# A change to a kernel

A Trainium2 kernel in raw Bass. Each change is traced through the code before it is run; then its result is given, and at the end why.

## The inputs

From the reference program:

~~~python
D_MODEL = 1024
BATCH = 1
SEQ = 1024
DEPTH = 1
DEC_BATCH = 8
DEC_SEQ = 8
PAST_LEN = 2048
PAGE_SIZE = 128
HEAD_DIM = 64
MIX_WIDTH = D_MODEL
RET_HEADS = MIX_WIDTH // 2 // HEAD_DIM
SWA_HEADS = MIX_WIDTH // 2 // HEAD_DIM
SWA_KV_HEADS = 2
SWA_GROUP = SWA_HEADS // SWA_KV_HEADS
WINDOW = 128
SWA_BLOCK = WINDOW
RET_CHUNK = 128
D_FF = ((8 * D_MODEL // 3 + 127) // 128) * 128
RET_W = RET_HEADS * HEAD_DIM
SWA_W = SWA_HEADS * HEAD_DIM
KV_W = SWA_KV_HEADS * HEAD_DIM
IN_COLS = 4 * RET_W + SWA_W + 2 * KV_W
LN_EPS = 1e-5
GN_EPS = 1e-5
DN_ALPHA = (2.0 * DEPTH) ** 0.25
DN_BETA = (8.0 * DEPTH) ** -0.25
kernel_name = "hymba_retention_swa_sink_macaron_deepnorm_step"
_drawn_inputs = setup_inputs
def setup_inputs(seed: int = 0) -> dict:
    key = jax.random.key(seed)
    ks = jax.random.split(key, 18)
    n = lambda i, shape: jax.random.normal(ks[i], shape, jnp.float32)
    return {
        "x_prompt": n(0, (BATCH, SEQ, D_MODEL)),
        "x_sample": n(1, (DEC_BATCH, DEC_SEQ, D_MODEL)),
        "state_ret": 0.5 * n(2, (DEPTH, DEC_BATCH, RET_HEADS, HEAD_DIM, HEAD_DIM)),
        "cache_swa_k": n(3, (DEPTH, DEC_BATCH, WINDOW, SWA_KV_HEADS, HEAD_DIM)),
        "cache_swa_v": n(4, (DEPTH, DEC_BATCH, WINDOW, SWA_KV_HEADS, HEAD_DIM)),
        "ln_gain": 1.0 + 0.02 * n(5, (DEPTH, 3, D_MODEL)),
        "ln_bias": 0.02 * n(6, (DEPTH, 3, D_MODEL)),
        "w_in": n(7, (DEPTH, D_MODEL, IN_COLS)) * D_MODEL ** -0.5,
        "ret_gn_w": 1.0 + 0.02 * n(8, (DEPTH, RET_W)),
        "swa_sinks": 0.5 * n(9, (DEPTH, SWA_HEADS)),
        "w_out": n(10, (DEPTH, MIX_WIDTH, D_MODEL)) * (MIX_WIDTH ** -0.5 * DN_BETA),
        "ffn1_gate": n(11, (DEPTH, D_MODEL, D_FF)) * D_MODEL ** -0.5,
        "ffn1_up": n(12, (DEPTH, D_MODEL, D_FF)) * D_MODEL ** -0.5,
        "ffn1_down": n(13, (DEPTH, D_FF, D_MODEL)) * (D_FF ** -0.5 * DN_BETA),
        "ffn2_gate": n(14, (DEPTH, D_MODEL, D_FF)) * D_MODEL ** -0.5,
        "ffn2_up": n(15, (DEPTH, D_MODEL, D_FF)) * D_MODEL ** -0.5,
        "ffn2_down": n(16, (DEPTH, D_FF, D_MODEL)) * (D_FF ** -0.5 * DN_BETA),
    }
def setup_inputs(seed=0):
    import zlib
    import numpy as np
    out = dict(_drawn_inputs(seed))
    spreads = {}
    factors = {'ret_gn_w': 8.0, 'swa_sinks': 7.676}
    for name, (base, spread) in spreads.items():
        noise = np.random.default_rng([zlib.crc32(name.encode()), seed]).standard_normal(out[name].shape)
        drawn = base * np.exp(spread * noise) if base else spread * noise
        out[name] = __import__('jax').numpy.asarray(drawn.astype(out[name].dtype))
    for name, factor in factors.items():
        out[name] = (out[name] * factor).astype(out[name].dtype)
    return out
~~~

## The kernel

This version passes the check below. Parts that the changes do not touch are left out, as marked.

~~~python
from contextlib import ExitStack
from types import SimpleNamespace
import numpy as np
import concourse.bass as bass
from concourse import mybir
F32 = mybir.dt.float32
F32R = mybir.dt.float32r
ACT = mybir.ActivationFunctionType
ALU = mybir.AluOpType
AX = mybir.AxisListType
P = 128
D_MODEL = 1024
# ... lines 13 to 15 left out
SEQ = 1024
DEC_BATCH, DEC_SEQ = 8, 8
DEC = DEC_BATCH * DEC_SEQ
# ... lines 19 to 23 left out
WINDOW = 128
BLOCKS = SEQ // P
# ... lines 26 to 35 left out
    def put(self, name, shape, dtype=F32):
        t = self.nc.alloc_sbuf_tensor_at(name, shape, dtype, offset=self.at)
        self.at += -(-int(np.prod(shape[1:])) * 4 // 32) * 32
        return t
# ... lines 40 to 44 left out
def load_stage(core, x_in, small_in, small, ones_mean, ones_head, eps, acc, xh, xl):
    sem = lambda n: core.semaphore("load_" + n)
# ... lines 47 to 64 left out
    def scalar(act, c):
        a, b = CHUNKS[c]
        act.wait_ge(x_loaded[c], 16)
        act.activation(xh[:, :, a:b], acc[:, :, a:b], ACT.Copy).then_inc(hi_done, 1)
# ... lines 69 to 77 left out
def ffn_stage(core, tag, at, w_in, acc, xh, xl, x_ready, acc_ready, room=None):
# ... lines 79 to 89 left out
    sem = lambda n: core.semaphore(tag + n)
# ... lines 91 to 120 left out
    def round_part(act, f, s, j):
        act.wait_ge(staged[j], 16 * f + 16)
        act.activation(w_hi[s][j][:, :, :].rearrange("p k n -> p (k n)"), stage[:, j, :],
                       ACT.Copy).then_inc(hi_done, 1)
# ... lines 125 to 127 left out
    def scalar(act):
# ... lines 129 to 133 left out
        def round_h(f, s, c):
            a, b = CHUNKS[c]
            act.wait_ge(pair_free, 2 + 3 * f + c + 1)
            act.activation(h_hi[s][:, a:b], h_full[:, c, 0:b - a], ACT.Copy).then_inc(h_hi_done, 1)
# ... lines 138 to 246 left out
def norm_stage(core, tag, at, scale, acc, gain, bias, ones_mean, eps, xh=None, xl=None, rescale=None,
# ... lines 248 to 251 left out
    sem = lambda n: core.semaphore(tag + n)
# ... lines 253 to 316 left out
    def scalar(act):
# ... lines 318 to 331 left out
        def affine_and_round(c):
# ... lines 333 to 338 left out
            if xh is not None:
                act.wait_ge(affine, c + 1)
                act.activation(xh[:, :, a:b], acc[:, :, a:b], ACT.Copy).then_inc(hi_done, 1)
# ... lines 342 to 375 left out
TOKEN_TILES = BLOCKS + 1
TURN_BATCHES = [(0, 3), (3, 6), (6, 9)]
def tile_tokens(n):
    return (P * n, P * n + P) if n < BLOCKS else (SEQ, TOK)
def retention_projection_stage(core, at, w_in, w_small, xh, xl, ident, q_t, k_t, gate_t, k_tok, v_tok,
# ... lines 381 to 389 left out
    sem = lambda n: core.semaphore(tag + n)
    proj_ps, turn_ps = core.banks[0:4], core.banks[4:7]
# ... lines 392 to 395 left out
    turned = sem("turned")
# ... lines 397 to 408 left out
    def round_tile(act, t, j):
        act.wait_ge(staged[j % 2], 32 * t + 16 * (j // 2) + 16)
        act.activation(w_hi[j % 2][:, :], stage[:, j % 2, :], ACT.Copy).then_inc(hi_done, 1)
# ... lines 412 to 414 left out
    def scalar(act):
        def evacuate(t, j):
            if j == K:
                act.wait_ge(turned, 6 * t + 3)
                act.wait_ge(k_copied, 3 + 3 * t)
            if j == V:
                act.wait_ge(turned, 6 * t + 6)
            for c, (a, b) in enumerate(CHUNKS):
                act.wait_ge(proj_done, 3 + 12 * t + 3 * j + c + 1)
                ps = proj_ps[(3 * j + c) % 4][:, 0:b - a]
                if j == Q:
                    out, func = q_t[:, bass.ds(t, 1), a:b].rearrange("p o n -> p (o n)"), ACT.Copy
                elif j == K:
                    out, func = k_turn[:, a:b], ACT.Copy
                elif j == V:
                    out, func = v_turn[:, a:b], ACT.Copy
# ... lines 431 to 446 left out
    def gpsimd_early(pool):
        pool.sem_inc(k_copied, 3)
        split(pool, 0, 0)
        pool.memset(k_tok[:, BLOCKS, :], 0.0).then_inc(zeroed, 1)
        pool.memset(v_tok[:, BLOCKS, :], 0.0).then_inc(zeroed, 1)
# ... lines 452 to 464 left out
    def tensor(pe):
        pe.sem_inc(turned, 6)
# ... lines 467 to 474 left out
        def turn(t, src, j):
            pe.wait_ge(proj_free, 4 + 12 * t + 3 * j + 3)
            for n, (u0, u1) in enumerate(TURN_BATCHES):
                pe.wait_ge(turn_free, 6 * t + 3 * (j - K) + n + 1)
                for u in range(u0, u1):
                    a, b = tile_tokens(u)
                    mm = pe.transpose(turn_ps[n][0:b - a, P * (u - u0):P * (u - u0) + P],
                                      src[:, a:b], ident[:, :])
                mm.then_inc(turned, 1)
# ... lines 484 to 492 left out
    def vector(dve):
        dve.sem_inc(turn_free, 3)
        dve.wait_ge(zeroed, 2)
        def step(t):
            for j in (K, V):
                for n, (u0, u1) in enumerate(TURN_BATCHES):
                    dve.wait_ge(turned, 6 + 6 * t + 3 * (j - K) + n + 1)
                    heads = bass.ds(t * P, P)
                    for u in range(u0, u1):
                        rows = P if u < BLOCKS else DEC
                        ps = turn_ps[n][0:rows, P * (u - u0):P * (u - u0) + P]
                        if j == V:
                            i = dve.tensor_copy(v_tok[0:rows, u, heads], ps)
                        else:
                            decay = (k_decay if u < BLOCKS else k_decay_dec)[0:rows, bass.ds(2 * t, 2)]
                            i = dve.tensor_tensor(
                                k_tok[0:rows, u, heads].rearrange("p (h n) -> p h n", h=2),
                                ps.rearrange("p (h n) -> p h n", h=2),
                                decay.unsqueeze(2).to_broadcast([rows, 2, HD]), ALU.mult)
# ... lines 512 to 516 left out
def retention_stage(core, at, tables, g_chunk, g_dec, state_in, q_t, k_t, k_tok, v_tok, state_out,
# ... lines 518 to 530 left out
    LAST = BLOCKS
    sem = lambda n: core.semaphore(tag + n)
    score_ps, out_ps, kv_ps = [core.banks[0:2], core.banks[2:4]], core.banks[4:6], core.banks[6:8]
    tables_in, dec_in = sem("tables_in"), sem("dec_in")
    scored, masked, q_ready, kv_done, state_done, out_done, out_read, owned, stored, dec_state_done, \
        zeroed = map(sem, ("scored", "masked", "q_ready", "kv_done", "state_done", "out_done",
# ... lines 537 to 542 left out
    def sync(sp):
# ... lines 544 to 548 left out
        sp.wait_ge(state_done, PAIRS * BLOCKS)
        sp.dma_start(state_out, state[(BLOCKS - 1) % 2][:, :, :]).then_inc(stored, 16)
# ... lines 551 to 553 left out
    def gpsimd(pool):
        pool.wait_ge(tables_in, 80)
        for n in range(LAST + 1):
            a, b, w = tokens(n)
            if n >= 2:
                pool.wait_ge(out_done, n - 1)
            decay = q_decay if n < LAST else q_decay_dec
            pool.tensor_tensor(q_dec[n % 2][:, :, 0:w], q_t[:, :, a:b], decay[:, :, :],
                               ALU.mult).then_inc(q_ready, 1)
            if n == 0:
                for hd in range(HEADS):
                    pool.tensor_tensor(
                        v_own[:, hd, :, :],
                        v_tok[0:DEC, LAST, HD * hd:HD * hd + HD].unsqueeze(1).to_broadcast([DEC, DEC_BATCH, HD]),
                        own[0:DEC, :].unsqueeze(2).to_broadcast([DEC, DEC_BATCH, HD]),
                        ALU.mult).then_inc(owned, 1)
    def tensor(pe):
# ... lines 571 to 588 left out
        def output(n):
            a, b, w = tokens(n)
            pe.wait_ge(masked, 2 * n + 2)
            if n == LAST:
                pe.wait_ge(zeroed, 1)
            if n >= 1:
                pe.wait_ge(out_read, 2 * n)
            if 1 <= n < LAST:
                pe.wait_ge(state_done, PAIRS * n)
            pe.wait_ge(q_ready, n + 1)
            if n == LAST:
                pe.wait_ge(dec_in, 16)
            for h in range(2):
                d = slice(HD * h, HD * h + HD)
                for t in range(PAIRS):
                    mm = pe.matmul(out_ps[h][d, w * t:w * t + w], v_tok[:, n, head(t, h)],
                                   probs[n % 2][:, h, w * t:w * t + w], start=True, stop=n == 0)
                    if n == LAST:
                        for s in range(DEC_BATCH):
                            i = slice(DEC_SEQ * s, DEC_SEQ * s + DEC_SEQ)
                            mm = pe.matmul(out_ps[h][d, w * t + i.start:w * t + i.stop],
                                           state_dec[d, t, s, :], q_dec[n % 2][d, t, i],
                                           start=False, stop=s == DEC_BATCH - 1)
                    elif n >= 1:
                        mm = pe.matmul(out_ps[h][d, w * t:w * t + w], state[(n - 1) % 2][d, t, :],
                                       q_dec[n % 2][d, t, 0:w], start=False, stop=True)
            mm.then_inc(out_done, 1)
        pe.wait_ge(tables_in, 80)
        scores(0)
        for n in range(LAST + 1):
            if n < LAST:
                scores(n + 1)
                key_values(n)
            output(n)
        for t in range(PAIRS):
            if t < 2:
                pe.wait_ge(state_done, PAIRS * BLOCKS)
# ... lines 626 to 628 left out
            for h in range(2):
                mm = pe.matmul(kv_ps[t % 2][HD * h:HD * h + HD, :], k_tok[0:DEC, LAST, head(t, h)],
                               v_own[:, 2 * t + h, :, :].rearrange("p b e -> p (b e)"), start=True, stop=True)
            mm.then_inc(kv_done, 1)
    def vector(dve):
        dve.wait_ge(tables_in, 80)
        for n in range(LAST + 1):
            a, b, w = tokens(n)
            if n == LAST:
                dve.wait_ge(out_done, n - 1)
                dve.memset(probs[n % 2][DEC:P, :, :], 0.0).then_inc(zeroed, 1)
            for h in range(2):
                dve.wait_ge(scored, 2 * n + h + 1)
                if n >= 2:
                    dve.wait_ge(out_done, n - 1)
                table = (mask if n < LAST else mask_dec)[0:w, h, :, :].rearrange("p t i -> p (t i)")
                dve.tensor_tensor(probs[n % 2][0:w, h, 0:w * PAIRS], score_ps[n % 2][h][0:w, 0:w * PAIRS],
                                  table, ALU.mult).then_inc(masked, 1)
            if n == LAST:
                break
            dve.wait_ge(kv_done, n + 1)
            if n >= 2:
                dve.wait_ge(out_done, n)
# ... lines 652 to 659 left out
        dve.wait_ge(out_done, LAST + 1)
        for t in range(PAIRS):
            dve.wait_ge(kv_done, BLOCKS + t + 1)
# ... lines 663 to 665 left out
    def scalar(act):
        for n in range(LAST + 1):
            a, b, w = tokens(n)
            act.wait_ge(out_done, n + 1)
            act.wait_ge(q_ready, n + 1)
            for h in range(2):
                d = slice(HD * h, HD * h + HD)
                act.activation(q_t[d, :, a:b], out_ps[h][d, 0:w * PAIRS].rearrange("p (t i) -> p t i", i=w),
                               ACT.Copy).then_inc(out_read, 1)
    return SimpleNamespace(sync=sync, gpsimd=gpsimd, tensor=tensor, vector=vector, scalar=scalar)
def group_norm_stage(core, at, gn_sum, gn_spread, ones_head, eps, gn_w, o_t, gate_t, mix_hi, mix_lo):
# ... lines 677 to 682 left out
    sem = lambda n: core.semaphore(tag + n)
# ... lines 684 to 756 left out
    def scalar(act):
# ... lines 758 to 770 left out
        def round_mix(c):
            a, b = CHUNKS[c]
            act.wait_ge(gated, PAIRS * c + PAIRS)
            act.activation(mix_hi[:, 0:PAIRS, a:b], o_t[:, :, a:b], ACT.Copy).then_inc(hi_done, 1)
# ... lines 775 to 786 left out
def attention_projection_stage(core, at, w_in, xh, xl, ident, q_t, k_t, v_tok):
    tag = "ap_"
    m = Layout(core.nc, at)
    stage, w_hi, w_lo = weight_buffers(m, tag)
    v_turn = m.put(tag + "v_turn", [P, TOK])
    K, V = PAIRS, PAIRS + 1
    TILES = PAIRS + 2
    sem = lambda n: core.semaphore(tag + n)
    ps, turn_ps = core.banks[0:6], core.banks[6:8]
    staged = [sem(f"staged{s}") for s in range(2)]
    hi_done, lo_done = sem("hi_done"), sem("lo_done")
    proj_done = sem("proj_done")
    proj_free = sem("proj_free")
    turned, turn_free, zeroed = sem("turned"), sem("turn_free"), sem("zeroed")
    def sync(sp):
        for s in range(2):
            sp.dma_start(stage[:, s, :], w_in[s]).then_inc(staged[s], 16)
        with sp.Fori(1, TILES // 2) as i:
            for s in range(2):
                sp.wait_ge(lo_done, 2 * i + s - 1)
                sp.dma_start(stage[:, s, :], w_in[bass.ds(2 * i + s, 1), :, :].rearrange("a p n -> (a p) n")).then_inc(staged[s], 16)
    def scalar(act):
        act.sem_inc(proj_free, 6)
        def round_tile(i, s):
            act.wait_ge(staged[s], 16 * i + 16)
            act.activation(w_hi[s][:, :], stage[:, s, :], ACT.Copy).then_inc(hi_done, 1)
        def evacuate(tile, s, out):
            for c, (a, b) in enumerate(CHUNKS):
                act.wait_ge(proj_done, 3 + 3 * tile + c + 1)
                act.activation(out(a, b), ps[3 * s + c][:, 0:b - a], ACT.Copy).then_inc(proj_free, 1)
        round_tile(0, 0)
        with act.Fori(0, PAIRS // 2) as i:
            for s in range(2):
                act.wait_ge(proj_done, 3 + 6 * i + 3 * s)
                round_tile(i + s, 1 - s)
                evacuate(2 * i + s, s,
                         lambda a, b: q_t[:, bass.ds(2 * i + s, 1), a:b].rearrange("p o n -> p (o n)"))
        act.wait_ge(proj_done, 3 + 3 * K)
        round_tile(PAIRS // 2, 1)
        evacuate(K, 0, lambda a, b: k_t[:, a:b])
        evacuate(V, 1, lambda a, b: v_turn[:, a:b])
    def gpsimd(pool):
        pool.memset(v_tok[:, BLOCKS, :], 0.0).then_inc(zeroed, 1)
        with pool.Fori(0, TILES // 2) as i:
            for s in range(2):
                pool.wait_ge(hi_done, 2 * i + s + 1)
                pool.tensor_tensor(w_lo[s][:, :], stage[:, s, :], w_hi[s][:, :].bitcast(F32),
                                   ALU.subtract).then_inc(lo_done, 1)
    def tensor(pe):
        pe.sem_inc(proj_done, 3)
        with pe.Fori(0, TILES // 2) as i:
            for s in range(2):
                pe.wait_ge(lo_done, 2 * i + s + 1)
                for c, (a, b) in enumerate(CHUNKS):
                    pe.wait_ge(proj_free, 6 * i + 3 * s + c + 1)
                    project_tile(pe, ps[3 * s + c], w_hi[s], w_lo[s], xh, xl, a, b).then_inc(proj_done, 1)
        pe.wait_ge(proj_free, 6 + 3 * TILES)
        for n, (u0, u1) in enumerate(TURN_BATCHES):
            if n == 2:
                pe.wait_ge(turn_free, 1)
            for u in range(u0, u1):
                a, b = tile_tokens(u)
                mm = pe.transpose(turn_ps[n % 2][0:b - a, P * (u - u0):P * (u - u0) + P], v_turn[:, a:b],
                                  ident[:, :])
            mm.then_inc(turned, 1)
    def vector(dve):
        dve.wait_ge(zeroed, 1)
        for n, (u0, u1) in enumerate(TURN_BATCHES):
            dve.wait_ge(turned, n + 1)
            for u in range(u0, u1):
                rows = P if u < BLOCKS else DEC
                i = dve.tensor_copy(v_tok[0:rows, u, :], turn_ps[n % 2][0:rows, P * (u - u0):P * (u - u0) + P])
            i.then_inc(turn_free, 1)
    return SimpleNamespace(sync=sync, scalar=scalar, gpsimd=gpsimd, tensor=tensor, vector=vector)
def attention_stage(core, at, at_caches, tables, sinks, sinks_dec, caches, q_t, k_t, v_tok, ident,
                    mix_hi, mix_lo, outs):
    tag = "at_"
    m = Layout(core.nc, at)
    bias = m.put(tag + "bias", [P, KVH, GROUP, 2 * P])
    bias_dec = m.put(tag + "bias_dec", [P, KVH, 2, P + DEC])
    SLOTS = 3
    scores = [m.put(f"{tag}scores{i}", [P, GROUP * 2 * P]) for i in range(SLOTS)]
    turned = [m.put(f"{tag}turned{i}", [P, GROUP * P]) for i in range(2)]
    stats = [m.put(f"{tag}stats{i}", [P, 6, GROUP]) for i in range(SLOTS)]
    q_rows = m.put(tag + "q_rows", [P, DEC_BATCH, GROUP, DEC_SEQ])
    TOP, NEG, SUM, SINK, DEN, INV = range(6)
    mc = Layout(core.nc, at_caches)
    k_cache = mc.put(tag + "k_cache", [P, DEC_BATCH, WINDOW])
    v_cache = mc.put(tag + "v_cache", [P, DEC_BATCH, P])
    ITEMS = [(n, h) for n in range(BLOCKS + 1) for h in range(KVH)]
    LAST = len(ITEMS)
    KEYS = P + DEC
    sem = lambda n: core.semaphore(tag + n)
    score_ps, turn_ps, out_ps = [core.banks[0:2], core.banks[2:4]], core.banks[4:6], core.banks[6:8]
    tables_in, dec_in, scored, biased, maxed, topped, negated, sunk, exped, sink_exped, summed, inverted, \
        normed, turn_done, turn_read, out_done, hi_done, lo_done, stored, cached, q_ordered = map(sem, (
            "tables_in", "dec_in", "scored", "biased", "maxed", "topped", "negated", "sunk",
            "exped", "sink_exped", "summed", "inverted", "normed", "turn_done", "turn_read",
            "out_done", "hi_done", "lo_done", "stored", "cached", "q_ordered"))
    def shape(i):
        n, h = ITEMS[i]
        if n == BLOCKS:
            return 2, 0, KEYS
        return GROUP, (P if n == 0 else 0), 2 * P
    def scores_of(i):
        n, h = ITEMS[i]
        groups, k0, k1 = shape(i)
        width = KEYS if n == BLOCKS else 2 * P
        return scores[i % SLOTS][:, 0:groups * width].rearrange("p (g k) -> p g k", g=groups)[:, :, k0:k1]
    def per_group(i, what):
        return stats[i % SLOTS][:, what, 0:shape(i)[0]]
    def sinks_of(i):
        n, h = ITEMS[i]
        if n == BLOCKS:
            return sinks_dec[:, h:h + 1].to_broadcast([P, 2])
        return sinks[:, GROUP * h:GROUP * h + GROUP]
    def sync(sp):
        sp.dma_start(bias[:, :, :, :], tables["bias"]).then_inc(tables_in, 16)
        sp.dma_start(bias_dec[:, :, :, :], tables["bias_dec"]).then_inc(tables_in, 16)
        sp.dma_start(k_cache[:, :, :], caches["k"]).then_inc(dec_in, 16)
        sp.dma_start(v_cache[:, :, :], caches["v"]).then_inc(dec_in, 16)
        sp.dma_start(outs["k_prompt"], k_t[:, SEQ - WINDOW:SEQ]).then_inc(stored, 16)
        sp.dma_start(outs["v_prompt"], v_tok[:, BLOCKS - 1, :]).then_inc(stored, 16)
        sp.dma_start(outs["k_dec"][:, :, WINDOW - DEC_SEQ:WINDOW],
                     k_t[:, SEQ:TOK].rearrange("p (b i) -> p b i", i=DEC_SEQ)).then_inc(stored, 16)
        for s in range(DEC_BATCH):
            sp.dma_start(outs["v_dec"][s, WINDOW - DEC_SEQ:WINDOW, :],
                         v_tok[DEC_SEQ * s:DEC_SEQ * s + DEC_SEQ, BLOCKS, :]).then_inc(stored, 16)
        sp.wait_ge(dec_in, 32)
        sp.dma_start(outs["k_dec"][:, :, 0:WINDOW - DEC_SEQ], k_cache[:, :, DEC_SEQ:WINDOW]).then_inc(stored, 16)
        sp.dma_start(outs["v_dec"][:, 0:WINDOW - DEC_SEQ, :].rearrange("b k n -> k b n"),
                     v_cache[DEC_SEQ:WINDOW, :, :]).then_inc(stored, 16)
        sp.wait_ge(stored, 16 * (5 + DEC_BATCH))
    def tensor(pe):
        def score(i):
            n, h = ITEMS[i]
            d = slice(HD * h, HD * h + HD)
            if i >= 2:
                pe.wait_ge(biased, i - 1)
            if n == BLOCKS:
                pe.wait_ge(dec_in, 32)
                pe.wait_ge(q_ordered, GROUP)
                for s in range(DEC_BATCH):
                    rows = slice(32 * (s % 4), 32 * (s % 4) + 32)
                    half = KEYS * (s // 4)
                    q = q_rows[d, s, :, :].rearrange("p t i -> p (t i)")
                    pe.matmul(score_ps[i % 2][0][rows, half:half + P], q, k_cache[d, s, :], start=True, stop=True)
                    mm = pe.matmul(score_ps[i % 2][0][rows, half + P:half + KEYS], q, k_t[d, SEQ:TOK],
                                   start=True, stop=True)
            else:
                k0 = P if n == 0 else 0
                for t in range(GROUP):
                    col = 2 * P * (t % 2)
                    mm = pe.matmul(score_ps[i % 2][t // 2][:, col + k0:col + 2 * P],
                                   q_t[d, t, P * n:P * n + P], k_t[d, P * (n - 1) + k0:P * (n + 1)],
                                   start=True, stop=True)
            mm.then_inc(scored, 1)
        def transposes(i):
            n, h = ITEMS[i]
            pe.wait_ge(normed, i + 1)
            if i:
                pe.wait_ge(turn_read, 2 * i)
            p = scores[i % SLOTS]
            if n == BLOCKS:
                for half in range(2):
                    pe.transpose(turn_ps[0][:, P * half:P * half + P], p[:, KEYS * half:KEYS * half + P], ident[:, :])
                for half in range(2):
                    mm = pe.transpose(turn_ps[1][0:DEC, P * half:P * half + P],
                                      p[:, KEYS * half + P:KEYS * half + KEYS], ident[:, :])
            else:
                for kb in range(1 if n == 0 else 0, 2):
                    for t in range(GROUP):
                        mm = pe.transpose(turn_ps[kb][:, P * t:P * t + P],
                                          p[:, P * (2 * t + kb):P * (2 * t + kb) + P], ident[:, :])
            mm.then_inc(turn_done, 1)
        def output(i):
            n, h = ITEMS[i]
            d = slice(HD * h, HD * h + HD)
            pe.wait_ge(turn_read, 2 * i + 2)
            if i >= 2:
                pe.wait_ge(lo_done, i - 1)
            if n == BLOCKS:
                for half in range(2):
                    mm = pe.matmul(out_ps[h][d, P * half:P * half + P], v_tok[:, BLOCKS, d],
                                   turned[1][:, P * half:P * half + P], start=True, stop=False)
                    for s in range(4 * half, 4 * half + 4):
                        col = slice(32 * s, 32 * s + 32)
                        mm = pe.matmul(out_ps[h][d, col], v_cache[:, s, d], turned[0][:, col],
                                       start=False, stop=s % 4 == 3)
            else:
                first = 1 if n == 0 else 0
                for kb in range(first, 2):
# ... lines 979 to 991 stand in the diff
            n, h = ITEMS[i]
            groups, k0, k1 = shape(i)
            dve.wait_ge(scored, i + 1)
            if i >= SLOTS:
                dve.wait_ge(turn_done, i - SLOTS + 1)
            out = scores_of(i)
            if n == BLOCKS:
                ps = score_ps[i % 2][0][:, 0:2 * KEYS].rearrange("p (g k) -> p g k", g=2)
                dve.scalar_tensor_tensor(out, ps, QSCALE, bias_dec[:, h, :, :], ALU.mult, ALU.add)\
                   .then_inc(biased, 1)
            else:
                for j in range(2):
                    ps = score_ps[i % 2][j][:, :].rearrange("p (g k) -> p g k", g=2)[:, :, k0:k1]
                    x = dve.scalar_tensor_tensor(out[:, 2 * j:2 * j + 2, :], ps, QSCALE,
                                                 bias[:, h, 2 * j:2 * j + 2, k0:k1], ALU.mult, ALU.add)
                x.then_inc(biased, 1)
        def top(i):
            dve.wait_ge(biased, i + 1)
            if i >= SLOTS:
                dve.wait_ge(normed, i - SLOTS + 1)
            dve.tensor_reduce(per_group(i, TOP), scores_of(i), AX.X, ALU.max).then_inc(maxed, 1)
            dve.wait_ge(maxed, i + 1)
            dve.tensor_tensor(per_group(i, TOP), per_group(i, TOP), sinks_of(i), ALU.max).then_inc(topped, 1)
            dve.wait_ge(topped, i + 1)
            dve.tensor_tensor(per_group(i, SINK), sinks_of(i), per_group(i, TOP), ALU.subtract).then_inc(sunk, 1)
            dve.tensor_scalar(per_group(i, NEG), per_group(i, TOP), -1.0, None, ALU.mult).then_inc(negated, 1)
        def denominator(i):
            dve.wait_ge(sink_exped, i + 1)
            dve.tensor_tensor(per_group(i, DEN), per_group(i, SUM), per_group(i, SINK), ALU.add).then_inc(summed, 1)
            dve.wait_ge(summed, i + 1)
            dve.reciprocal(per_group(i, INV), per_group(i, DEN)).then_inc(inverted, 1)
        def low_part(i):
            n, h = ITEMS[i]
            d = slice(HD * h, HD * h + HD)
            dve.wait_ge(hi_done, i + 1)
            if n == BLOCKS:
                for t in range(GROUP):
                    x = dve.tensor_tensor(
                        mix_lo[d, PAIRS + t, SEQ:TOK].rearrange("p (b i) -> p b i", i=DEC_SEQ),
                        out_ps[h][d, 0:2 * P].rearrange("p (b t i) -> p b t i", t=GROUP, i=DEC_SEQ)[:, :, t, :],
                        mix_hi[d, PAIRS + t, SEQ:TOK].rearrange("p (b i) -> p b i", i=DEC_SEQ).bitcast(F32),
                        ALU.subtract)
                x.then_inc(lo_done, 1)
            else:
                dve.tensor_tensor(mix_lo[d, PAIRS:2 * PAIRS, P * n:P * n + P],
# ... lines 1037 to 1050 stand in the diff
            act.wait_ge(negated, i + 1)
            s = scores_of(i)
            for g in range(shape(i)[0]):
                act.activation(s[:, g, :], s[:, g, :], ACT.Exp, bias=stats[i % SLOTS][:, NEG, g:g + 1],
                               accum_out=stats[i % SLOTS][:, SUM, g:g + 1]).then_inc(exped, 1)
            act.activation(per_group(i, SINK), per_group(i, SINK), ACT.Exp).then_inc(sink_exped, 1)
        def read_turned(i):
            n, h = ITEMS[i]
            act.wait_ge(turn_done, i + 1)
            if i:
                act.wait_ge(out_done, i)
            for kb in range(2):
                if n == 0 and kb == 0:
                    act.sem_inc(turn_read, 1)
                    continue
                rows = DEC if n == BLOCKS and kb == 1 else P
                cols = 2 * P if n == BLOCKS else GROUP * P
                if rows < P and h == 0:
                    act.wait_ge(cached, 1)
                act.activation(turned[kb][0:rows, 0:cols], turn_ps[kb][0:rows, 0:cols], ACT.Copy)\
                   .then_inc(turn_read, 1)
        def high_part(i):
            n, h = ITEMS[i]
            d = slice(HD * h, HD * h + HD)
            act.wait_ge(out_done, i + 1)
            if n == BLOCKS:
                for t in range(GROUP):
                    x = act.activation(
                        mix_hi[d, PAIRS + t, SEQ:TOK].rearrange("p (b i) -> p b i", i=DEC_SEQ),
                        out_ps[h][d, 0:2 * P].rearrange("p (b t i) -> p b t i", t=GROUP, i=DEC_SEQ)[:, :, t, :],
                        ACT.Copy)
                x.then_inc(hi_done, 1)
# ... lines 1083 to 1094 stand in the diff
                .then_inc(q_ordered, 1)
        for i in range(LAST):
            n, h = ITEMS[i]
            groups, k0, k1 = shape(i)
            if i == LAST - 2:
                pool.wait_ge(out_done, i)
                pool.memset(turned[1][:, :], 0.0).then_inc(cached, 1)
            pool.wait_ge(inverted, i + 1)
            s = scores_of(i)
            pool.tensor_tensor(s, s, per_group(i, INV).unsqueeze(2).to_broadcast([P, groups, k1 - k0]),
                               ALU.mult).then_inc(normed, 1)
    return SimpleNamespace(sync=sync, tensor=tensor, vector=vector, scalar=scalar, gpsimd=gpsimd)
def output_projection_stage(core, at, w_out, mix_hi, mix_lo, xh, xl, acc):
    tag = "op_"
    m = Layout(core.nc, at)
    stage, w_hi, w_lo = weight_buffers(m, tag)
    sem = lambda n: core.semaphore(tag + n)
    ps = core.banks[0:6]
    staged = [sem(f"staged{s}") for s in range(2)]
    hi_done, lo_done = sem("hi_done"), sem("lo_done")
    proj_done = sem("proj_done")
    proj_free = sem("proj_free")
    summed = sem("summed")
    def sync(sp):
        for s in range(2):
            sp.dma_start(stage[:, s, :], w_out[s]).then_inc(staged[s], 16)
        with sp.Fori(1, KT // 2) as i:
            for s in range(2):
                sp.wait_ge(lo_done, 2 * i + s - 1)
                sp.dma_start(stage[:, s, :], w_out[bass.ds(2 * i + s, 1), :, :].rearrange("a p n -> (a p) n")).then_inc(staged[s], 16)
    def scalar(act):
        act.wait_ge(staged[0], 16)
        act.activation(w_hi[0][:, :], stage[:, 0, :], ACT.Copy).then_inc(hi_done, 1)
        act.wait_ge(staged[1], 16)
        act.activation(w_hi[1][:, :], stage[:, 1, :], ACT.Copy).then_inc(hi_done, 1)
        with act.Fori(1, KT // 2) as i:
            for s in range(2):
                act.wait_ge(staged[s], 16 * i + 16)
                act.wait_ge(proj_done, 6 * i + 3 * s - 3)
                act.activation(w_hi[s][:, :], stage[:, s, :], ACT.Copy).then_inc(hi_done, 1)
    def gpsimd(pool):
        with pool.Fori(0, KT // 2) as i:
            for s in range(2):
                pool.wait_ge(hi_done, 2 * i + s + 1)
                pool.tensor_tensor(w_lo[s][:, :], stage[:, s, :], w_hi[s][:, :].bitcast(F32),
                                   ALU.subtract).then_inc(lo_done, 1)
    def tensor(pe):
        with pe.Fori(0, KT // 2) as i:
            for s in range(2):
                pe.wait_ge(lo_done, 2 * i + s + 1)
                for c, (a, b) in enumerate(CHUNKS):
                    pe.wait_ge(proj_free, 6 * i + 3 * s + c + 1)
                    project_tile(pe, ps[3 * s + c], w_hi[s], w_lo[s], mix_hi, mix_lo, a, b).then_inc(proj_done, 1)
    def vector(dve):
        dve.sem_inc(proj_free, 6)
        with dve.Fori(0, KT // 2) as i:
            for s in range(2):
                for c, (a, b) in enumerate(CHUNKS):
                    u = 6 * i + 3 * s + c
                    one = lambda t: t[:, bass.ds(2 * i + s, 1), a:b].rearrange("p o n -> p (o n)")
                    dve.wait_ge(proj_done, u + 1)
                    dve.scalar_tensor_tensor(one(acc), one(xh).bitcast(F32), ALPHA, ps[3 * s + c][:, 0:b - a],
                                             ALU.mult, ALU.add).then_inc(proj_free, 1)
                    dve.wait_ge(proj_free, 6 + u + 1)
                    dve.scalar_tensor_tensor(one(acc), one(xl).bitcast(F32), ALPHA, one(acc),
                                             ALU.mult, ALU.add).then_inc(summed, 1)
    return SimpleNamespace(sync=sync, scalar=scalar, gpsimd=gpsimd, tensor=tensor, vector=vector,
                           products_done=(proj_done, len(CHUNKS) * KT), acc_ready=(summed, len(CHUNKS) * KT))
SMALL = {}
for _name, _width in (("ln_gain", 3 * KT), ("ln_bias", 3 * KT), ("gn_w", PAIRS), ("g_chunk", PAIRS),
                      ("g_dec", PAIRS), ("sinks", HEADS), ("sinks_dec", KVH), ("k_decay", HEADS),
                      ("k_decay_dec", HEADS), ("ident", P)):
    _at = sum(s.stop - s.start for s in SMALL.values())
    SMALL[_name] = slice(_at, _at + _width)
SMALL_W = SMALL["ident"].stop
def decoder_layer_kernel(nc, i, o):
    with ExitStack() as ctx:
        core = SimpleNamespace(
            nc=nc, semaphore=lambda name: ctx.enter_context(nc.semaphore(name)),
            banks=[ctx.enter_context(nc.psum_tensor(f"bank{n}", [P, 512], F32)) for n in range(8)])
        decoder_layer(core, i, o)
def one_stage_block(nc, stage):
    with nc.Block() as block:
        block.sync(stage.sync)
        block.tensor(stage.tensor)
        block.vector(stage.vector)
        block.scalar(stage.scalar)
        block.gpsimd(stage.gpsimd)
def decoder_layer(core, i, o):
    nc = core.nc
# ... lines 1185 to 1309 left out
def shape_constants():
# ... lines 1311 to 1319 left out
    def rows(a):
# ... lines 1321 to 1330 left out
    cached = i8[:, None] + WINDOW - np.arange(WINDOW)[None, :]
    bias_dec = np.empty((P, KVH, 2, P + DEC))
    for h in range(KVH):
        for half in range(2):
            sl = slopes[GROUP * h + t4][:, None]
            new = i8[:, None] - pos[None, :]
            mine = (4 * half + s4)[:, None] == seq[None, :]
            bias_dec[:, h, half, :WINDOW] = np.where(cached <= WINDOW, -sl * cached, MASKED)
            bias_dec[:, h, half, WINDOW:] = np.where(mine & (new >= 0), -sl * new, MASKED)
# ... lines 1340 to 1345 left out
    small = {
# ... lines 1347 to 1349 left out
        "k_decay_dec": rows(np.exp((DEC_SEQ - 1.0 - pos)[:, None] * log_g) * QSCALE),
# ... lines 1351 to 1354 left out
    tables = {
        "mask": decay_mask(dist, dist >= 0),
        "mask_dec": rows(decay_mask(dist_dec, same & (dist_dec >= 0))),
        "q_decay": q_tab(idx),
        "q_decay_dec": q_tab(pos),
        "own": rows((seq[:, None] == np.arange(DEC_BATCH)[None, :]).astype(np.float64)),
# ... lines 1361 to 1436 left out
~~~

## The check

Each version is built for the chip and then run in the instruction-level simulator with its race detector on. The run must end, and the outputs must be finite and agree with the reference within bounds. A version can fail by a data race, a semaphore race, a deadlock, NaN or inf, wrong values, a read of memory that it has not written, or a refusal by the build. The simulator fills memory that was never written with NaN and refuses most reads of bytes that still belong to an earlier tile.

## Change 1, to the kernel above

~~~diff
--- before.py
+++ after.py
@@ -979,13 +979,15 @@
                     mm = pe.matmul(out_ps[h][d, :], v_tok[:, n - 1 + kb, d], turned[kb][:, :],
                                    start=kb == first, stop=kb == 1)
             mm.then_inc(out_done, 1)
-        score(0)
-        score(1)
-        for i in range(LAST):
-            transposes(i)
-            if i + 2 < LAST:
-                score(i + 2)
-            output(i)
+        for i in range(SLOTS):
+            score(i)
+        for i in range(LAST + 1):
+            if i < LAST:
+                transposes(i)
+            if i + SLOTS < LAST:
+                score(i + SLOTS)
+            if i:
+                output(i - 1)
     def vector(dve):
         dve.wait_ge(tables_in, 32)
         def add_bias(i):
@@ -1037,14 +1039,14 @@
                                   out_ps[h][d, :].rearrange("p (t q) -> p t q", t=GROUP),
                                   mix_hi[d, PAIRS:2 * PAIRS, P * n:P * n + P].bitcast(F32),
                                   ALU.subtract).then_inc(lo_done, 1)
-        for i in range(LAST + 3):
-            if i < LAST:
-                add_bias(i)
-                top(i)
-            if 1 <= i <= LAST:
-                denominator(i - 1)
-            if i >= 3:
-                low_part(i - 3)
+        for i in range(-SLOTS, LAST + 1):
+            if 0 <= i + SLOTS - 1 < LAST:
+                denominator(i + SLOTS - 1)
+            if i + SLOTS < LAST:
+                add_bias(i + SLOTS)
+                top(i + SLOTS)
+            if i >= 1:
+                low_part(i - 1)
     def scalar(act):
         def exponentials(i):
             n, h = ITEMS[i]
@@ -1083,12 +1085,15 @@
             else:
                 act.activation(mix_hi[d, PAIRS:2 * PAIRS, P * n:P * n + P],
                                out_ps[h][d, :].rearrange("p (t q) -> p t q", t=GROUP), ACT.Copy).then_inc(hi_done, 1)
-        exponentials(0)
-        for i in range(LAST):
-            if i + 1 < LAST:
-                exponentials(i + 1)
-            read_turned(i)
-            high_part(i)
+        for i in range(SLOTS):
+            exponentials(i)
+        for i in range(LAST + 1):
+            if i < LAST:
+                read_turned(i)
+            if i + SLOTS < LAST:
+                exponentials(i + SLOTS)
+            if i:
+                high_part(i - 1)
     def gpsimd(pool):
         for t in range(GROUP):
             pool.tensor_copy(q_rows[:, :, t, :], q_t[:, t, SEQ:TOK].rearrange("p (b i) -> p b i", i=DEC_SEQ))\
~~~

### Trace

1. Hunks in diff order.
- Tensor: the prologue now issues score(0..2). Trip i of 0..18 then issues transposes(i), score(i+3), output(i-1). It touches score_ps, turn_ps, out_ps and scored, biased, normed, turn_read, turn_done, out_done, lo_done.
- Vector: trips -3..18 run denominator(i+2), add_bias(i+3), top(i+3), low_part(i-1). They touch scores[i % 3], stats[i % 3] and mix_lo.
- Scalar: exponentials(0..2), then read_turned(i), exponentials(i+3), high_part(i-1). They touch scores, stats, turned and mix_hi.
- Pool: no line changes. The loop still holds `pool.wait_ge(out_done, i)` at `i == LAST - 2`.
Sizes: BLOCKS = 8 and KVH = 2, so ITEMS has 18 entries, LAST = 18, SLOTS = 3. No buffer grows.

2. Can the prologue start? score(0) and score(1) wait on nothing. score(2) waits for biased >= 1, which add_bias(0) gives on vector trip -3. Trip -2 runs denominator(0), which waits for sink_exped 1; exponentials(0) needs negated 1 from top(0), already issued. Trip -1 runs denominator(1), add_bias(2) and top(2) on scored 3. The prologue completes.

3. Trip 0. transposes(0) needs normed 1. Pool gives it after inverted 1 from denominator(0). score(3) waits for biased >= 2, and item 1 was the last user of score_ps[1], so the bank is free. read_turned(0) comes after exponentials(2), and that needs top(2), issued on trip -1. It adds one by `act.sem_inc(turn_read, 1)` and one by the copy, so turn_read is 2. add_bias(3) wants scored 4 and turn_done 1, both coming.

4. Trip 1. transposes(1) waits for normed 2 and turn_read 2. score(4) waits for biased 3. output(0) waits for turn_read 2. On scalar, read_turned(1) waits for turn_done 2 and out_done 1. Could its early sem_inc satisfy a wait meant for item 0? It sits behind out_done 1, and output(0) already waited for turn_read 2; transposes(1) also precedes it through turn_done 2. The count remains unambiguous.

5. Middle trip, i = 6. Tensor: transposes(6) on normed 7 and turn_read 12 (read_turned(5)), score(9) on biased 8, output(5) on turn_read 12 and lo_done 4 (low_part(3), vector trip 4). Scalar: read_turned(6) on turn_done 7 and out_done 6, exponentials(9) on negated 10, high_part(5) on out_done 6. Vector: denominator(8) on sink_exped 9 (scalar trip 5), add_bias(9) on scored 10 and turn_done 7, top(9) on normed 7, low_part(5) on hi_done 6. high_part(5) follows exponentials(9), whose top(9) precedes low_part(5). No cycle among these three queues, with Pool supplying normed 7 from inverted 7.

6. Are slots reused too early with scores three ahead? add_bias(9) overwrites scores[0], last read by transposes(6), and `dve.wait_ge(turn_done, i - SLOTS + 1)` is turn_done 7. For stats[0], the TOP write is behind normed 7, so Pool has read INV of item 6. SUM and SINK of item 6 were consumed by denominator(6), which waited on summed 7 before its reciprocal. exponentials(9) writes SUM only after negated 10. These orders hold.

7. PSUM sharing. score(i) reuses a bank after biased i-1, both halves read. turn_ps is rewritten after turn_read 2i. `turned` is rewritten after out_done i, hence after output(i-1). out_ps[h] is rewritten by output(i) after lo_done i-1, which is low_part(i-2) on the same h, itself behind hi_done. The Trainium skill's PSUM page warns of collisions per bank and quadrant; none of these pairs can overlap.

8. Decode items are 16 and 17. score(16) is on tensor trip 13 and needs dec_in 32 and q_ordered 4. Sync issues both cache loads without waiting on later stages, and the four Pool copies precede Pool's loop. Their q_t source is not written in this stage. This closes by `.then_inc(q_ordered, 1)` standing ahead of the loop.

9. Is Pool's extra wait compatible with the output delay? On Pool trip 16 the order is `pool.wait_ge(out_done, i)` with i = 16, then `pool.memset(turned[1][:, :], 0.0)`, then the inverted wait and the multiply giving normed 17. Each output gives one out_done, so the count 16 needs output(15).

10. Where is output(15)? With `if i: output(i - 1)`, it is on tensor trip 16. That trip begins with transposes(16), whose first line is `pe.wait_ge(normed, i + 1)`, normed >= 17. At the end of trip 15 only output(14) has been issued, so out_done is 15.

11. Could normed reach 17 otherwise? `normed` is incremented only by the Pool multiply, once per item. After item 15 it is 16. The seventeenth multiply is behind Pool's wait for out_done 16. Tensor holds output(15) behind normed 17. out_done has no other incrementer. The instruction streams are in program order, and a sequencer wait is not overtaken here: the skill's reordering on the tensor queue is limited to pulling weight loads ahead.

12. Comparison with the old order: tensor ran transposes(15), score(17), output(15), then transposes(16). output(15) needed only read_turned(15) and lo_done 14, so Pool's wait was met. The hunk moved output(15) behind transposes(16) and left Pool's wait at 16.

13. What do the others do then? Scalar's read_turned(16) waits for turn_done 17 and stops. Vector trip 15 issues denominator(17), fed by exponentials(17) on scalar trip 14, and low_part(14) follows high_part(14). Trip 16 waits for hi_done 16 and stops. Nothing breaks the two-queue cycle.

14. Weighing: items 0 to 15 run with every reuse ordered, and no race or uninitialised read is found before the stop. At item 16 Pool waits for output(15), while tensor waits for Pool's multiply of item 16. The cycle is independent of timing, so the forecast is a hang on every schedule.

Verdict before the run: it deadlocks (chance of passing: 2 in 100).

### Result

The version deadlocked.

~~~text
DeadlockException: Deadlock detected!
simulate(): machine quiescent with 17 timeline(s) still parked — deadlock:
  core 0 I-4595: parked on SemWait { wait: SyncWait { sync_type: semaphore, id: 190, ant_name: Some("at_normed"), wait_mode: sem_ge_imm, wait_value: Some(17), wait_reg: None }, receive_overhead_ns: 12 }
  core 0 I-4948: parked on SemWait { wait: SyncWait { sync_type: semaphore, id: 194, ant_name: Some("at_hi_done"), wait_mode: sem_ge_imm, wait_value: Some(16), wait_reg: None }, receive_overhead_ns: 7 }
  core 0 I-5159: parked on SemWait { wait: SyncWait { sync_type: semaphore, id: 191, ant_name: Some("at_turn_done"), wait_mode: sem_ge_imm, wait_value: Some(17), wait_reg: None }, receive_overhead_ns: 4 }
  core 0 I-5218: parked on SemWait { wait: SyncWait { sync_type: semaphore, id: 193, ant_name: Some("at_out_done"), wait_mode: sem_ge_imm, wait_value: Some(16), wait_reg: None }, receive_overhead_ns: 35 }
[cut]
~~~

## Trying a fix

Steps 9 to 11 found this: `at_normed` 17 parks tensor and `at_out_done` 16 parks Pool; `at_turn_done` 17 and `at_hi_done` 16 merely follow. The message is cut. Pool must multiply before waiting; this keeps the delayed outputs and protects `turned[1]`.

~~~diff
--- before.py
+++ after.py
@@ -1102,11 +1102,11 @@
             n, h = ITEMS[i]
             groups, k0, k1 = shape(i)
-            if i == LAST - 2:
-                pool.wait_ge(out_done, i)
-                pool.memset(turned[1][:, :], 0.0).then_inc(cached, 1)
             pool.wait_ge(inverted, i + 1)
             s = scores_of(i)
             pool.tensor_tensor(s, s, per_group(i, INV).unsqueeze(2).to_broadcast([P, groups, k1 - k0]),
                                ALU.mult).then_inc(normed, 1)
+            if i == LAST - 2:
+                pool.wait_ge(out_done, i)
+                pool.memset(turned[1][:, :], 0.0).then_inc(cached, 1)
     return SimpleNamespace(sync=sync, tensor=tensor, vector=vector, scalar=scalar, gpsimd=gpsimd)
 def output_projection_stage(core, at, w_out, mix_hi, mix_lo, xh, xl, acc):
~~~

The multiply of item 16 now gives `normed` 17, so `transposes(16)` and then `output(15)` can run and supply `out_done` 16. Pool clears `turned[1]` only after its last prompt reader, and `read_turned(16)` still waits for `cached` before copying. Item 17's multiply comes later, but nothing before the memset needs it. No count or buffer size changes. A hidden fault in the decode items or the tail is the remaining risk, and the recount finds none. Chance of passing: 93 in 100.

The patched version passed the check.

The run confirms that the cycle is gone and that nothing it hid fails the check, though not on a chip, where the patched version was not run. The patch cures the fault and keeps the delayed outputs. It still holds item 17's multiply behind output(15). "Pool must multiply before waiting" is too strong: issuing output(15) before `transposes(16)` would also open the cycle, but give up the delay there.

## Why change 1 failed

A wait can be met only if the instruction that raises its count does not itself stand behind something the waiting engine issues later; the rule comes from the code's in-order streams. Before the change, output(15) came ahead of transposes(16) on tensor, which protected Pool's wait. A chip would hang too: the debugging page of the Trainium skill lists unsatisfiable semaphore waits as a cause of hangs (not run).

The trace in hindsight. The forecast was right, and steps 9 to 11 decided it. Step 13 also placed the stops of scalar and vector, and both are printed.

Step 14 is false in "items 0 to 15 run": output(15) never issues, so only items 0 to 14 finish, and item 15 stops after its transposes and its copies to `turned`. Step 10 had that right.

The failing run settled that the prologue, the decode scores and the earlier trips do not deadlock first. The pass of the patched version adds that the check finds no fault in the decode items and the tail either.

To carry over. When a software pipeline moves an output behind the next item's first stage, recheck every wait on that output's semaphore in the other engines' loops, above all special-case waits for one item, and ask whether the moved instruction now waits for what that engine does afterwards.
